# A change to a kernel

A Trainium2 kernel in raw Bass. Each change is traced through the code before it is run; then its result is given, and at the end why.

## The inputs

From the reference program:

~~~python
D_MODEL = 1024
BATCH = 1
SEQ = 256
DEPTH = 1
DILATED_PATTERNS = ((128, 1), (512, 4), (2048, 16))
N_GROUPS = len(DILATED_PATTERNS)
HEADS_PER_GROUP = 4
N_HEADS_A = N_GROUPS * HEADS_PER_GROUP
HEAD_DIM = 128
QKV_WIDTH = N_HEADS_A * HEAD_DIM
ATTN_OUT = HEADS_PER_GROUP * HEAD_DIM
CONV_DIM = D_MODEL
CONV_WIDTH = 31
D_FF = 2816
FFN_CONV_WIDTH = 3
N_BUCKETS = 32
MAX_DISTANCE = 2048
IN_WIDTH = 3 * QKV_WIDTH + 2 * CONV_DIM + 2 * D_MODEL
RMS_EPS = 1e-6
LN_EPS = 1e-5
NEG_INF = -1e30
CHUNK = 64
Q_BLOCK = 128
D_A = D_MODEL // 2
N_A = 64
H_A = D_A // N_A
LORA_W = max(32, int(round(1.8 * D_A ** 0.5 / 32)) * 32)
LORA_A = max(32, int(round(1.8 * D_A ** 0.5 / 32)) * 32)
LORA_G = max(32, int(round(0.6 * D_A ** 0.8 / 32)) * 32)
LNX_EPS = 64e-5
D_B = D_MODEL // 2
HD_B = 64
H_B = D_B // HD_B
D_FF_2 = ((8 * D_MODEL // 3 + 255) // 256) * 256
SHIFT_COLS = 3 * D_A + LORA_W + LORA_A + LORA_G
FOX_COLS = 3 * D_B + H_B
_drawn_inputs = setup_inputs
def setup_inputs(seed=0):
    out = dict(first_inputs(seed))
    for name, value in second_inputs(seed + 1).items():
        if name != "x":
            out[name + "_2"] = value
    return out
def setup_inputs(seed=0):
    import zlib
    import numpy as np
    out = dict(_drawn_inputs(seed))
    spreads = {}
    factors = {'b_gate': 7.942,
     'conv_ln_b': 3.286,
     'ffn_conv_b': 3.199,
     'ffn1_norm_2': 4.361,
     'mix_norm_2': 3.067,
     'rwkv_w_up_2': 8.0,
     'rwkv_a0_2': 8.0,
     'rwkv_k_k_2': 53.776,
     'rwkv_k_a_2': 6.026,
     'rwkv_lnx_g_2': 33.593,
     'rwkv_lnx_b_2': 64.0,
     'fox_f_bias_2': 2.793,
     'fox_q_norm_2': 8.0,
     'fox_k_norm_2': 8.0,
     'ffn2_norm_2': 4.808}
    for name, (base, spread) in spreads.items():
        noise = np.random.default_rng([zlib.crc32(name.encode()), seed]).standard_normal(out[name].shape)
        drawn = base * np.exp(spread * noise) if base else spread * noise
        out[name] = __import__('jax').numpy.asarray(drawn.astype(out[name].dtype))
    for name, factor in factors.items():
        out[name] = (out[name] * factor).astype(out[name].dtype)
    return out
~~~

## The kernel

This version passes the check below. Parts that the changes do not touch are left out, as marked.

~~~python
import math
from contextlib import ExitStack
import numpy as np
import concourse.bass as bass
from concourse import mybir
F32 = mybir.dt.float32
F32R = mybir.dt.float32r
ALU = mybir.AluOpType
ACT = mybir.ActivationFunctionType
AX = mybir.AxisListType
P = 128
T = 256
TT = T // P
D = 1024
NT = D // P
# ... lines 16 to 39 left out
RING = 3
CW = 2048
# ... lines 42 to 61 left out
        self.count = {}
    def value(self, name):
        return self.count.get(name, 0)
    def one(self, name):
        self.count[name] = self.count.get(name, 0) + 1
        return 1
def block_pair(nc, inp, out, scratch, shifted):
    ctx = ExitStack()
    with ctx:
        S = Signals(nc, ctx)
        def sb(name, shape, dt=F32):
            return ctx.enter_context(nc.sbuf_tensor(name, shape, dt))
        bank = [ctx.enter_context(nc.psum_tensor(f"bank{b}", [P, 512], F32)) for b in range(8)]
        raw = [sb(f"w_raw{s}", [P, CW]) for s in range(RING)]
        w_hi = [sb(f"w_hi{s}", [P, CW], F32R) for s in range(RING)]
# ... lines 77 to 87 stand in the diff
        def region(at, *shape):
            n = int(np.prod(shape))
            assert at + n <= ARENA
            v = arena[:, at:at + n]
            if len(shape) == 2:
                v = v.rearrange("p (a b) -> p a b", a=shape[0])
            if len(shape) == 3:
                v = v.rearrange("p (a b c) -> p a b c", a=shape[0], b=shape[1])
            return v
        def flat(v):
            return v.rearrange("p a b -> p (a b)")
        def pairs(b):
            return bank[b][:, :].rearrange("p (m t) -> p m t", m=2)
        def over(v, n):
            return v[:, None, :].to_broadcast([P, n, v.shape[1]])
        rows, staged = {}, []
        def stage(name, group, row, ap, lo=0):
            rows[name] = group * P + row
            staged.append((group, row, lo, ap))
        at = 0
# ... lines 108 to 114 left out
        at = 0
# ... lines 116 to 128 left out
        at = 2 * P
# ... lines 130 to 138 left out
        def col(name, t=0, lo=0, hi=P):
            return par[lo:hi, rows[name] + t:rows[name] + t + 1]
# ... lines 141 to 170 left out
        A_WO = len(chunks)
        for r in range(4):
            add((row_chunk(inp["w_out"], r), 0))
        A_END = len(chunks)
# ... lines 175 to 201 left out
        ffn_at = {}
# ... lines 203 to 205 left out
        B0 = len(chunks)
# ... lines 207 to 223 left out
        for r in range(4):
            add((row_chunk(inp["w_out_2"], r), 0))
        ffn_at[2] = feed_forward(lambda i: gate_source(2, i), lambda i: val_source(2, i),
# ... lines 227 to 233 stand in the diff
            landed.append(used[n % RING])
        q_t, k_t = region(0, GROUPS * HPG, T), region(3072, GROUPS * HPG, T)
# ... lines 236 to 243 left out
        gate_c = sq[:, :, :].rearrange("p q (m t) -> p (q m) t", m=2)
        mixed_a = region(3072, NT, T)
# ... lines 246 to 260 stand in the diff
        r_s, k_s, v_s = region(6144, HT, T), region(7168, HT, T), region(8192, HT, T)
# ... lines 262 to 267 left out
        early = region(17414, HT, T)
# ... lines 269 to 277 left out
        late, late_sq = region(4096, HT, T), region(5120, HT, T)
# ... lines 279 to 287 left out
        for n in [*range(A_PA), *range(B0, B_RP)]:
# ... lines 289 to 294 stand in the diff
        LEVELS = 5
        FUNITS = HT * TT
# ... lines 297 to 341 left out
        def ar_part(k):
# ... lines 343 to 350 stand in the diff
                else:
                    by_columns(n, n % RING, bank_of[n], fresh=fresh, midway=midway)
# ... lines 353 to 369 left out
            def turn_factors(src, b):
                for t in range(HT):
                    for tt in range(TT):
# ... lines 373 to 380 stand in the diff
            for t in range(HT):
# ... lines 382 to 585 left out
            for n in range(B_FP, ffn_at[2]):
                if n < B_WO:
                    r = n - B_FP
                    pe.wait_ge(S["f_out_lo"], FUNITS)
                    by_rows(n, n % RING, 4, Y_hi, Y_lo, HT + 2 * r, r == 0, r == 1)
# ... lines 591 to 598 stand in the diff
                    done = name
                    a.activation(flat(dst[:, 8 * f:8 * f + 8, :]), bank[b + f][:, :], ACT.Copy).then_inc(
# ... lines 601 to 760 left out
            v.tensor_scalar(nabs, z, -1.0, None, ALU.mult).then_inc(S["dve_step"], told.one("dve_step"))
# ... lines 762 to 796 left out
            v.tensor_scalar(z, z, 0.0, None, ALU.min).then_inc(S["dve_step"], told.one("dve_step"))
            dve.wait_ge(S["dve_step"], told.value("dve_step"))
            v.tensor_tensor(nabs, nabs, z, ALU.subtract).then_inc(S["dve_step"], told.one("dve_step"))
# ... lines 800 to 806 left out
                v.tensor_tensor(o, o, bank[4 + f][:, :], ALU.mult).then_inc(S["dve_step"], told.one("dve_step"))
# ... lines 808 to 813 left out
            v.tensor_tensor(flat(k_s), flat(k_s), flat(early), ALU.mult).then_inc(S["dve_step"], told.one("dve_step"))
            dve.wait_ge(S["dve_step"], told.value("dve_step"))
            v.tensor_tensor(flat(rate), flat(rate), flat(kk), ALU.mult).then_inc(S["dve_step"], told.one("dve_step"))
# ... lines 817 to 892 left out
                    v.tensor_tensor(state_t, state_t, src, ALU.add).then_inc(S["dve_step"], told.one("dve_step"))
# ... lines 894 to 992 left out
                        v.tensor_tensor(o, o, pairs(p), ALU.mult).then_inc(S["dve_step"], told.one("dve_step"))
# ... lines 994 to 999 left out
                    v.tensor_tensor(gb, gb, pairs(4 + p), ALU.mult).then_inc(S["dve_step"], told.one("dve_step"))
# ... lines 1001 to 1009 left out
        def _(sp):
            told = Count()
            def load(n, slot, parts):
# ... lines 1013 to 1016 left out
                elif n >= RING:
                    sp.wait_ge(S["w_lo"], n - (BY_POOL + 2))
                for src, c0 in parts:
# ... lines 1020 to 1026 stand in the diff
            for group, row, lo, ap in staged:
                if group > 0:
# ... lines 1029 to 1036 stand in the diff
                    sp.dma_start(out[0, t * P:(t + 1) * P, 512 * h:512 * (h + 1)],
                                 out_t[:, t, 512 * h:512 * (h + 1)]).then_inc(S["out_stored"], 16)
            sp.wait_ge(S["out_stored"], 16 * 2 * TT)
# ... lines 1040 to 1082 left out
            def split(n):
                pool.wait_ge(S["w_hi"], n + 1)
                g.tensor_tensor(w_lo[n % RING][:, :], raw[n % RING][:, :], w_hi[n % RING][:, :].bitcast(F32),
                                ALU.subtract).then_inc(S["w_lo_pool"], told.one("w_lo_pool"))
# ... lines 1087 to 1115 left out
        def _(act):
# ... lines 1117 to 1119 left out
            def split(n):
                if n >= TOTAL:
                    return
                slot = n % RING
                act.wait_ge(S[f"w_landed{slot}"], landed[n])
                if n > 2:
                    act.wait_ge(S["chunk_used"], n - 2)
                a.activation(w_hi[slot][:, :], raw[slot][:, :], ACT.Copy).then_inc(S["w_hi"], told.one("w_hi"))
            def square(p, source):
# ... lines 1129 to 1170 stand in the diff
                    n, c = ap.shape
# ... lines 1172 to 1178 stand in the diff
                def taps(side, i, done):
                    for m in range(2):
                        a.activation(acc[:, side, m, :], u_t[:, side, m * T:m * T + T], ACT.Identity,
                                     bias=tap_bias(side, i, m), scale=tap(side, i, m, 2)).then_inc(
# ... lines 1183 to 1290 left out
            for n in range(A_PA, A_END):
# ... lines 1292 to 1300 left out
                if n == A_WO - 1 or n == A_WO:
                    for p in (0, 1) if n < A_WO else (2, 3):
                        act.wait_ge(S["mixed"], p + 1)
                        a.activation(X_hi[:, 2 * p:2 * p + 2, :], mixed_a[:, 2 * p:2 * p + 2, :], ACT.Copy).then_inc(
                            S["mixed_hi"], told.one("mixed_hi"))
# ... lines 1306 to 1337 stand in the diff
                slot = n % RING
                dve.wait_ge(S["w_hi"], n + 1)
# ... lines 1340 to 1346 stand in the diff
                    v.reciprocal(rcol[:, 0:2], rcol[:, 2:4]).then_inc(S["rcol"], told.one("rcol"))
                    dve.wait_ge(S["rcol"], told.value("rcol"))
                    c = 0
                v.tensor_scalar(diag[:, 0, :], ident[:], rcol[:, c:c + 1], None, ALU.mult).then_inc(
                    S["dve_step"], told.one("dve_step"))
# ... lines 1352 to 1363 stand in the diff
                state["rstd"] += 1
                state["spread"] += 1
            def out_bank(n, dst, other=None):
                b = bank_of[n]
                dve.wait_ge(S["chunk_used"], n + 1)
# ... lines 1369 to 1412 stand in the diff
                def convolve(side, i, done, ready):
                    dve.wait_ge(S[ready], i * 2 + 2)
# ... lines 1415 to 1445 left out
                def low_part(i):
                    dve.wait_ge(S["f_ready"], told.value("f_ready"))
                    dve.wait_ge(S["f_hi"], before + i + 1)
                    y = slice(2 * (i % 2), 2 * (i % 2) + 2)
                    v.tensor_tensor(flat(Y_lo[:, y, :]), f_t, flat(Y_hi[:, y, :]).bitcast(F32),
                                    ALU.subtract).then_inc(S["f_lo"], told.one("f_lo"))
# ... lines 1452 to 1469 left out
                product(FPAIRS - 1)
# ... lines 1471 to 1489 stand in the diff
            dve.wait_ge(S["par_ready"], told.value("par_ready"))
# ... lines 1491 to 1594 left out
            for n in range(A_PA, A_END):
# ... lines 1596 to 1600 left out
                if n == A_AO + 1:
                    dve.wait_ge(S["gate_a"], NT)
                    dve.wait_ge(S["chunk_used"], A_PB)
                    for p in range(4):
                        v.tensor_tensor(mixed_a[:, 2 * p:2 * p + 2, :], gate_a[:, 2 * p:2 * p + 2, :],
                                        pairs(4 + p), ALU.mult).then_inc(S["attn_gated"], told.one("attn_gated"))
                    dve.wait_ge(S["gate_c"], NT)
                if n == A_WO - 1 or n == A_WO:
# ... lines 1609 to 1615 stand in the diff
                        v.tensor_tensor(gc, gc, pairs(p), ALU.mult).then_inc(S["dve_step"], told.one("dve_step"))
# ... lines 1617 to 1619 left out
                    for p in ps:
                        mp = mixed_a[:, 2 * p:2 * p + 2, :]
                        dve.wait_ge(S["mixed_hi"], p + 1)
                        v.tensor_tensor(X_lo[:, 2 * p:2 * p + 2, :], mp, X_hi[:, 2 * p:2 * p + 2, :].bitcast(F32),
# ... lines 1624 to 1651 stand in the diff
                elif isinstance(n, int) and n < BY_POOL:
                    pe.wait_ge(S["w_lo_pool"], n)
                else:
                    pe.wait_ge(S["w_lo"], n - (BY_POOL - 1))
            def three(o, w, x3, start=False, stop=False):
                (wh, wl), (xh, xl) = w, x3
# ... lines 1658 to 1667 stand in the diff
                        midway()
                    for m in range(2):
                        c = k * 256 + m * P
                        mm = three(bank[b][:, m * T:m * T + T], (w_hi[slot][:, c:c + P], w_lo[slot][:, c:c + P]),
                                   (hi[:, k, :], lo[:, k, :]), start=k == 0 and m == 0, stop=k == NT - 1)
                mm.then_inc(S["chunk_used"], told.one("chunk_used"))
                if fresh:
                    state["xg"] += 1
            def by_tokens(n, slot, b):
                split_ready(n)
                for k in range(NT):
                    wh, wl = (w[slot][:, k * 256:k * 256 + 256] for w in (w_hi, w_lo))
                    for t in range(TT):
                        xh, xl = (h[:, k, t * P:(t + 1) * P] for h in (X_hi, X_lo))
# ... lines 1682 to 1688 stand in the diff
                    steps = [(k, 2 * p + m) for p in range(4) for k in range(2) for m in range(2)]
                for at, (k, o) in enumerate(steps):
                    c = k * D + o * P
                    mm = three(bank[first_bank + o // 2][:, o % 2 * T:o % 2 * T + T],
                               (w_hi[slot][:, c:c + P], w_lo[slot][:, c:c + P]), (hi[:, k0 + k, :], lo[:, k0 + k, :]),
# ... lines 1694 to 1719 stand in the diff
                pe.wait_ge(S["diagonals"], state["diagonals"])
                for t in range(TT):
                    mm = pe.matmul(bank[3][:, t * P:t * P + P], ones[:, :], diag[:, t, :], start=True, stop=True)
                mm.then_inc(S["spread"], told.one("spread"))
# ... lines 1724 to 1731 stand in the diff
                        pe.wait_ge(S["gate_read"], i + before)
                    by_columns(at + 2, (b0 + 2) % RING, 2 * (1 - parity))
                    if first and i == 0:
                        pe.wait_ge(S["rstd"], state["rstd"])
                    else:
# ... lines 1737 to 1760 stand in the diff
            for n in range(A_GA):
                b = bank_of[n]
# ... lines 1763 to 1779 stand in the diff
                                       stop=True)
# ... lines 1781 to 1834 left out
            for n in range(A_PA, A_END):
# ... lines 1836 to 1846 left out
                elif n < A_WO:
                    r = n - A_PB
                    pe.wait_ge(S["silu_lo"], 2 + r + 1)
                    by_rows(n, n % RING, 0, X_hi, X_lo, 4 + 2 * r, False, r == 1, final=r == 1)
# ... lines 1851 to 1877 stand in the diff
    import concourse.bacc as _bacc
# ... lines 1879 to 1893 left out
~~~

## The check

Each version is built for the chip and then run in the instruction-level simulator with its race detector on. The run must end, and the outputs must be finite and agree with the reference within bounds. A version can fail by a data race, a semaphore race, a deadlock, NaN or inf, wrong values, a read of memory that it has not written, or a refusal by the build. The simulator fills memory that was never written with NaN and refuses most reads of bytes that still belong to an earlier tile.

## Change 1, to the kernel above

~~~diff
--- before.py
+++ after.py
@@ -77,11 +77,12 @@
         w_lo = [sb(f"w_lo{s}", [P, CW], F32R) for s in range(RING)]
         X_hi, X_lo = sb("X_hi", [P, NT, T], F32R), sb("X_lo", [P, NT, T], F32R)
         Y_hi, Y_lo = sb("Y_hi", [P, NT, T], F32R), sb("Y_lo", [P, NT, T], F32R)
-        x = sb("x", [P, NT, T])
+        x = sb("x", [P, TT, D])
         sq = sb("sq", [P, 4, 512])
         ident, ones, head_ones = sb("ident", [P, P]), sb("ones", [P, P]), sb("head_ones", [P, P])
         par = sb("par", [P, 5 * P])
         eps = sb("eps", [P, 4])
+        stat = sb("stat", [P, 18])
         rcol, rstd, diag = sb("rcol", [P, 4]), sb("rstd", [P, T]), sb("diag", [P, TT, P])
         ARENA = 18700
         arena = sb("arena", [P, ARENA])
@@ -227,7 +228,8 @@
                                  lambda i: down_source(2, i))
         TOTAL = len(chunks)
         BY_POOL = A_GA
-        LAYER_ENDS = (A_WO, A_END, ffn_at[1], B0, ffn_at[2], TOTAL)
+        HALF_FIRST = (B0, ffn_at[2])
+        TOKEN_ENDS = (A_END, ffn_at[1], B0, ffn_at[2], TOTAL)
         landed, used = [], [0] * RING
         for n, parts in enumerate(chunks):
             used[n % RING] += 16 * len(parts)
@@ -246,15 +248,14 @@
         onehot = region(13568, T)
         table = region(13568 + 256, GROUPS, 384)
         heads = region(13568 + 1408, 16)
-        x_in = region(0, TT, D)
         par_in = region(2048, 5, P)
         u_t = region(0, 2, 2 * T)
         acc = region(1024, 2, 2, T)
         act_t, f_t = region(2048, 2 * T), region(2560, 2 * T)
-        xg = region(4096, NT, T)
+        token_gain = region(8192, D)
         out_t = region(6144, TT, D)
         glu = region(3072, 2, 2, 2 * T)
-        gained = region(6144, 4, 2 * T)
+        gained = region(6144, TT, D)
         ar = region(0, NCH * HT, 2 * CHUNK)
         bonus, g_out = region(2048, HT, T), region(3072, HT, T)
         b_dec, k_dec = region(4096, HT, T), region(5120, HT, T)
@@ -289,6 +290,14 @@
             bank_of[n] = n % 3
             times[n % 3] += 1
             reads[n] = times[n % 3]
+        def turned_place(f, ends):
+            early, late = (2, 3), (4, 5)
+            if ends == B0:
+                early, late = (1, 3), (4, 6)
+            if ends in (0, ffn_at[2]):
+                early, late = (4, 5), (6, 7)
+            c = f % 4 // 2 * T
+            return bank[(early, late)[f // 4][f % 2]][:, c:c + T]
         def all_read(before):
             return [max([0] + [reads[n] for n in reads if n < before and bank_of[n] == b]) for b in range(3)]
         EXP_HALF = math.exp(-0.5)
@@ -343,8 +352,8 @@
             return ar.rearrange("p (c t) (k s) -> p t c k s", c=NCH, k=2)[:, :, :, k, :]
         def head(v, h, *rest):
             return v[(slice(HD * h, HD * (h + 1)), *rest)]
-        def pe_mixer(told, pe, state, by_columns, by_tokens, by_rows, sum_squares, spread):
-            def columns(n, fresh=False, tokens=False, midway=None):
+        def pe_mixer(told, pe, state, by_columns, by_tokens, by_rows, rows_to_tokens, turn_late_half, spread):
+            def columns(n, fresh=None, tokens=False, midway=None):
                 pe.wait_ge(S[f"bank{bank_of[n]}_read"], reads[n] - 1)
                 if tokens:
                     by_tokens(n, n % RING, bank_of[n])
@@ -373,8 +382,7 @@
                         mm = pe.transpose(bank[b + t // 2][:, t % 2 * T + tt * P:t % 2 * T + (tt + 1) * P],
                                           src[:, 2 * tt + t // 2, t % 2 * P:(t % 2 + 1) * P], ident[:])
                 mm.then_inc(S["factors_turned"], told.one("factors_turned"))
-            columns(B0, fresh=True)
-            sum_squares()
+            columns(B0, fresh=turn_late_half)
             columns(B0 + 1, midway=spread)
             pe.wait_ge(S["lora_landed"], 64)
             pe.wait_ge(S["lora_act"], 3)
@@ -591,8 +599,8 @@
                 else:
                     r = n - B_WO
                     pe.wait_ge(S["mixed_lo"], 4 + r + 1)
-                    by_rows(n, n % RING, 0, X_hi, X_lo, 2 * r, r == 0, r == 3, final=r == 3)
-        def act_mixer(told, act, a, split, square, root, spread, state):
+                    rows_to_tokens(n, n % RING, (X_hi, X_lo), 2 * r, r == 0, ffn_at[2] if r == 3 else None, base=0)
+        def act_mixer(told, act, a, split, spread, state):
             def copies(ready, count, dst, b, name):
                 act.wait_ge(S[ready], count)
                 for f in range(2):
@@ -1020,7 +1028,7 @@
                     k, c = src.shape[1], src.shape[2]
                     dst = raw[slot][:, :].rearrange("p (k c) -> p k c", k=k)[:, :, c0:c0 + c]
                     sp.dma_start(dst, src).then_inc(S[f"w_landed{slot}"], 16)
-            sp.dma_start(x_in, inp["x"].rearrange("a (t p) d -> p (a t) d", p=P)).then_inc(S["x_landed"], 16)
+            sp.dma_start(x[:, :, :], inp["x"].rearrange("a (t p) d -> p (a t) d", p=P)).then_inc(S["x_landed"], 16)
             for n in range(RING):
                 load(n, n % RING, chunks[n])
             sp.wait_ge(S["par_cleared"], 1)
@@ -1029,8 +1037,14 @@
                     n, c = ap.shape
                     sp.dma_start(par_in[row:row + n, group, lo:lo + c], ap).then_inc(S["rest_landed"], 16)
             sp.dma_start(heads[0:BUCKETS, 0:GROUPS * HPG], inp["rel_bias"]).then_inc(S["rel_landed"], 16)
+            gains = {A_WO: inp["norm_mix_post"][0, :], ffn_at[0] + 12: inp["norm_ffn_post"][0, :],
+                     ffn_at[2] + 12: inp["final_norm_2"]}
             for n in range(RING, TOTAL):
                 load(n, n % RING, chunks[n])
+                if n in gains:
+                    gain = gains[n]
+                    sp.dma_start(token_gain, bass.AP(gain.tensor, gain.offset, [[0, P], [1, D]])).then_inc(
+                        S["gain_landed"], 16)
             for t in range(TT):
                 for h in range(2):
                     sp.wait_ge(S["out_low" if h == 0 else "out_high"], t + 1)
@@ -1129,42 +1143,53 @@
                 if 4 * state["norm"] + p - 3 > 0:
                     act.wait_ge(S["sq_used"], 4 * state["norm"] + p - 3)
                 a.activation(sq[:, p, :], source, ACT.Square).then_inc(S["sq_ready"], told.one("sq_ready"))
-            def root(e):
+            def root_mean(t, halves, root, signal):
+                half, mean, whole = (stat[:, c + t:c + t + 1] for c in (0, 2, 4))
+                for h, (source, ready, count) in enumerate(halves):
+                    act.wait_ge(S[ready], count)
+                    a.activation(sq[:, h, :], source, ACT.Square, accum_out=half if h == 0 else whole).then_inc(
+                        S["half_squared"], told.one("half_squared"))
+                    act.wait_ge(S["half_squared"], told.value("half_squared"))
+                    if h == 0:
+                        a.activation(mean, half, ACT.Identity, bias=eps[:, 0:1], scale=1.0 / D).then_inc(
+                            S["act_step"], told.one("act_step"))
+                        act.wait_ge(S["act_step"], told.value("act_step"))
+                a.activation(root, whole, ACT.Sqrt, bias=mean, scale=1.0 / D).then_inc(S[signal], told.one(signal))
+            def tile_ready(last, t, h):
+                at = 2 * h + t if last in HALF_FIRST else 2 * t + h
+                if at == 3:
+                    return "chunk_used", last
+                return "tile_summed", 3 * TOKEN_ENDS.index(last) + at + 1
+            def token_root(t, ready):
+                root_mean(t, [(x[:, t, 512 * h:512 * (h + 1)], *ready(t, h)) for h in range(2)],
+                          rcol[:, 2 + t:3 + t], "column")
+            def root_table():
                 a.activation(small[:, 61:62], ones[:, 0:1], ACT.Sqrt)
-                act.wait_ge(S["sq_used"], 4 * state["norm"] + 4)
-                a.activation(rcol[:, 2:4], bank[3][:, 256:258], ACT.Sqrt, bias=eps[:, e:e + 1],
-                             scale=1.0 / D).then_inc(S["column"], told.one("column"))
-                act.wait_ge(S["column"], told.value("column"))
-                state["norm"] += 1
             def spread():
                 state["spread"] += 1
                 act.wait_ge(S["spread"], state["spread"])
                 a.activation(rstd[:], bank[3][:, 0:T], ACT.Copy).then_inc(S["rstd"], told.one("rstd"))
                 act.wait_ge(S["rstd"], told.value("rstd"))
-            def x_scaled(gain, ahead, first=False):
-                for p in range(4):
-                    act.wait_ge(S["x_updated"], 4 * state["upd"] + p + 1)
-                    for t in (2 * p, 2 * p + 1):
-                        a.activation(X_hi[:, t, :], x[:, t, :], ACT.Copy, scale=col(gain, t)).then_inc(
-                            S["xg_hi"], told.one("xg_hi"))
-                if first:
-                    split(1)
-                    act.wait_ge(S["constants"], 1)
-                for p in range(4):
-                    square(p, flat(x[:, 2 * p:2 * p + 2, :]))
+            def high_part(f, gain, ends):
+                act.wait_ge(S["x_turned"], state["upd"] * NT + f // 4 * 4 + 2 * (f % 2) + 2)
+                if f % 4 >= 2:
+                    act.wait_ge(S["xg_lo"], state["upd"] * NT + f - 2 + 1)
+                a.activation(X_hi[:, f, :], turned_place(f, ends), ACT.Copy, scale=col(gain, f)).then_inc(
+                    S["xg_hi"], told.one("xg_hi"))
+            def x_scaled(gain, ends, ahead):
+                for f in range(NT):
+                    high_part(f, gain, ends)
+                first = 4 * state["upd"] - 4
+                for t in range(TT):
+                    token_root(t, lambda t, h: ("x_updated", first + (2 * h + t if ends in HALF_FIRST else 2 * t + h) + 1))
                 state["upd"] += 1
-                root(0)
                 split(ahead)
                 spread()
             def post_norm(last):
-                for p in range(4):
-                    if p < 3:
-                        act.wait_ge(S["pair_summed"], 3 * LAYER_ENDS.index(last) + p + 1)
-                    else:
-                        act.wait_ge(S["chunk_used"], last)
-                    square(p, bank[4 + p][:, :])
-                root(0)
-                state["spread"] += 1
+                root_table()
+                for t in range(TT):
+                    root_mean(t, [(bank[4 + 2 * t + h][:, :], *tile_ready(last, t, h)) for h in range(2)],
+                              stat[:, 6 + t:7 + t], "post_root")
             act.wait_ge(S["par_cleared"], 1)
             for group, row, lo, ap in staged:
                 if group == 0:
@@ -1172,7 +1197,16 @@
                     act.dma_start(par_in[row:row + n, group, lo:lo + c], ap).then_inc(S["par_landed"], 16)
             split(0)
             act.wait_ge(S["par_ready"], 1)
-            x_scaled("norm_mix_pre", 2, first=True)
+            for f in range(NT):
+                high_part(f, "norm_mix_pre", 0)
+            state["upd"] += 1
+            split(1)
+            act.wait_ge(S["constants"], 1)
+            root_table()
+            for t in range(TT):
+                token_root(t, lambda t, h: ("x_landed", 16))
+            split(2)
+            spread()
             def feed(k):
                 b0, before = ffn_at[k], FPAIRS * state["ffn"]
                 state["ffn"] += 1
@@ -1306,32 +1340,31 @@
                 if A_WO - 1 <= n < A_END - 1:
                     split(n + 3)
             post_norm(A_END)
-            x_scaled("norm_ffn_pre", ffn_at[0] + 2)
+            x_scaled("norm_ffn_pre", A_END, ffn_at[0] + 2)
             feed(0)
             post_norm(ffn_at[1])
-            x_scaled("ffn1_norm_2", ffn_at[1] + 2)
+            x_scaled("ffn1_norm_2", ffn_at[1], ffn_at[1] + 2)
             feed(1)
-            x_scaled("mix_norm_2", B0 + 2)
-            act_mixer(told, act, a, split, square, root, spread, state)
-            x_scaled("ffn2_norm_2", ffn_at[2] + 2)
+            root_table()
+            x_scaled("mix_norm_2", B0, B0 + 2)
+            act_mixer(told, act, a, split, spread, state)
+            root_table()
+            x_scaled("ffn2_norm_2", ffn_at[2], ffn_at[2] + 2)
             feed(2)
-            for p in range(4):
-                act.wait_ge(S["x_updated"], 4 * state["upd"] + p + 1)
-                square(p, flat(x[:, 2 * p:2 * p + 2, :]))
-                for t in (2 * p, 2 * p + 1):
-                    a.activation(xg[:, t, :], x[:, t, :], ACT.Copy, scale=col("final_norm_2", t)).then_inc(
-                        S["xf_ready"], told.one("xf_ready"))
-            root(0)
-            act.wait_ge(S["rcol_final"], 1)
+            root_table()
             for t in range(TT):
-                act.wait_ge(S["high_back"], t + 1)
-                a.activation(out_t[:, t, 512:1024], bank[(2, 4)[t]][:, :], ACT.Copy, scale=rcol[:, t:t + 1]).then_inc(
-                    S["out_high"], told.one("out_high"))
+                root_mean(t, [(x[:, t, 512 * h:512 * (h + 1)], "x_updated", 16 + 2 * t + h + 1) for h in range(2)],
+                          stat[:, 6 + t:7 + t], "post_root")
+            for t in range(TT):
+                act.wait_ge(S["token_rstd"], t + 1)
+                act.wait_ge(S["y_gained"], 8 + 2 * t + 2)
+                o = out_t[:, t, 512:1024]
+                a.activation(o, o, ACT.Copy, scale=stat[:, 8 + t:9 + t]).then_inc(S["out_high"], told.one("out_high"))
         @block.vector
         def _(dve):
             told = Count()
             v = nc.vector
-            state = {"column": 0, "rstd": 0, "spread": 0, "xg": 0, "ffn": 0}
+            state = {"column": 0, "rstd": 0, "spread": 0, "xg": 0, "ffn": 0, "squared": 0}
             def split(n):
                 if n < BY_POOL or n >= TOTAL:
                     return
@@ -1340,7 +1373,7 @@
                 v.tensor_tensor(w_lo[slot][:, :], raw[slot][:, :], w_hi[slot][:, :].bitcast(F32),
                                 ALU.subtract).then_inc(S["w_lo"], told.one("w_lo"))
             def diagonals(invert=True):
-                state["column"] += 1
+                state["column"] += TT
                 dve.wait_ge(S["column"], state["column"])
                 c = 2
                 if invert:
@@ -1352,12 +1385,11 @@
                 v.tensor_scalar(diag[:, 1, :], ident[:], rcol[:, c + 1:c + 2], None, ALU.mult).then_inc(
                     S["diagonals"], told.one("diagonals"))
                 dve.wait_ge(S["diagonals"], told.value("diagonals"))
-            def x_low_pair(p, gain):
-                for t in (2 * p, 2 * p + 1):
-                    dve.wait_ge(S["xg_hi"], state["xg"] * NT + t + 1)
-                    v.scalar_tensor_tensor(out=X_lo[:, t, :], in0=x[:, t, :], scalar=col(gain, t),
-                                           in1=X_hi[:, t, :].bitcast(F32), op0=ALU.mult,
-                                           op1=ALU.subtract).then_inc(S["xg_lo"], told.one("xg_lo"))
+            def low_part(f, gain, ends):
+                dve.wait_ge(S["xg_hi"], state["xg"] * NT + f + 1)
+                v.scalar_tensor_tensor(out=X_lo[:, f, :], in0=turned_place(f, ends), scalar=col(gain, f),
+                                       in1=X_hi[:, f, :].bitcast(F32), op0=ALU.mult, op1=ALU.subtract).then_inc(
+                    S["xg_lo"], told.one("xg_lo"))
             def x_norm():
                 state["xg"] += 1
                 diagonals()
@@ -1369,44 +1401,51 @@
                 dve.wait_ge(S["rstd"], state["rstd"])
                 v.tensor_tensor(dst, pairs(b), over(rstd[:], 2), ALU.mult).then_inc(S[f"bank{b}_read"], 1)
                 dve.wait_ge(S[f"bank{b}_read"], reads[n])
-            def post_norm(gain, norms_before, next_gain):
-                for p in range(4):
-                    dve.wait_ge(S["sq_ready"], 4 * norms_before + p + 1)
-                    for m in range(2):
-                        v.tensor_scalar(gained[:, p, m * T:m * T + T], bank[4 + p][:, m * T:m * T + T],
-                                        col(gain, 2 * p + m), None, ALU.mult).then_inc(
-                            S["dve_step"], told.one("dve_step"))
-                diagonals()
-                state["spread"] += 1
-                dve.wait_ge(S["spread"], state["spread"])
-                for p in range(4):
-                    v.tensor_tensor(pairs(4 + p), gained[:, p, :].rearrange("p (m t) -> p m t", m=2),
-                                    over(bank[3][:, 0:T], 2), ALU.mult).then_inc(
+            def post_norm(last, next_gain):
+                e = TOKEN_ENDS.index(last)
+                dve.wait_ge(S["gain_landed"], 16 * (e + 1))
+                for t in range(TT):
+                    for h in range(2):
+                        c = slice(512 * h, 512 * (h + 1))
+                        dve.wait_ge(S["half_squared"], 4 * state["squared"] + 2 * t + h + 1)
+                        v.tensor_tensor(gained[:, t, c], bank[4 + 2 * t + h][:, :], token_gain[:, c], ALU.mult).then_inc(
+                            S["y_gained"], told.one("y_gained"))
+                    dve.wait_ge(S["post_root"], 2 * e + t + 1)
+                    v.reciprocal(stat[:, 8 + t:9 + t], stat[:, 6 + t:7 + t]).then_inc(
                         S["dve_step"], told.one("dve_step"))
                     dve.wait_ge(S["dve_step"], told.value("dve_step"))
-                    xp = flat(x[:, 2 * p:2 * p + 2, :])
-                    v.tensor_tensor(xp, xp, bank[4 + p][:, :], ALU.add).then_inc(
-                        S["x_updated"], told.one("x_updated"))
-                    dve.wait_ge(S["x_updated"], told.value("x_updated"))
-                    if p:
-                        x_low_pair(p - 1, next_gain)
-                x_low_pair(3, next_gain)
+                    dve.wait_ge(S["y_gained"], told.value("y_gained"))
+                    for h in range(2):
+                        c = slice(512 * h, 512 * (h + 1))
+                        v.scalar_tensor_tensor(out=x[:, t, c], in0=gained[:, t, c], scalar=stat[:, 8 + t:9 + t],
+                                               in1=x[:, t, c], op0=ALU.mult, op1=ALU.add).then_inc(
+                            S["x_updated"], told.one("x_updated"))
+                state["squared"] += 2
+                for f in range(NT):
+                    low_part(f, next_gain, last)
                 x_norm()
-            def residual(last, scale, next_gain=None, first_bank=4):
-                for p in range(4):
-                    if p < 3:
-                        dve.wait_ge(S["pair_summed"], 3 * LAYER_ENDS.index(last) + p + 1)
-                    else:
-                        dve.wait_ge(S["chunk_used"], last)
-                    xp = flat(x[:, 2 * p:2 * p + 2, :])
-                    v.scalar_tensor_tensor(out=xp, in0=bank[first_bank + p][:, :], scalar=scale, in1=xp,
-                                           op0=ALU.mult, op1=ALU.add).then_inc(S["x_updated"], told.one("x_updated"))
-                    dve.wait_ge(S["x_updated"], told.value("x_updated"))
-                    if p and next_gain:
-                        x_low_pair(p - 1, next_gain)
-                if next_gain:
-                    x_low_pair(3, next_gain)
-                    x_norm()
+            def residual_tile(last, scale, t, h, base=4):
+                at = 2 * h + t if last in HALF_FIRST else 2 * t + h
+                if at < 3:
+                    dve.wait_ge(S["tile_summed"], 3 * TOKEN_ENDS.index(last) + at + 1)
+                else:
+                    dve.wait_ge(S["chunk_used"], last)
+                o = x[:, t, 512 * h:512 * (h + 1)]
+                v.scalar_tensor_tensor(out=o, in0=bank[base + 2 * t + h][:, :], scalar=scale, in1=o, op0=ALU.mult,
+                                       op1=ALU.add).then_inc(S["x_updated"], told.one("x_updated"))
+            def residual(last, scale, next_gain, base=4):
+                residual_tile(last, scale, 0, 0, base)
+                residual_tile(last, scale, 1, 0, base)
+                low_part(0, next_gain, last)
+                low_part(1, next_gain, last)
+                residual_tile(last, scale, 0, 1, base)
+                low_part(2, next_gain, last)
+                low_part(3, next_gain, last)
+                residual_tile(last, scale, 1, 1, base)
+                for f in range(4, NT):
+                    low_part(f, next_gain, last)
+                state["squared"] += 1
+                x_norm()
             def feed(k):
                 b0, before = ffn_at[k], FPAIRS * state["ffn"]
                 state["ffn"] += 1
@@ -1471,19 +1510,15 @@
                 low_part(FPAIRS - 1)
                 split(b0 + 33)
                 split(b0 + 34)
-            for b in range(4):
-                dve.wait_ge(S["x_turned"], b + 1)
-                v.tensor_copy(flat(x[:, 2 * b:2 * b + 2, :]), bank[4 + b][:, :]).then_inc(
-                    S["x_updated"], told.one("x_updated"))
             dve.wait_ge(S["par_turned"], 1)
             v.tensor_copy(par[:, 0:P], bank[0][:, 0:P]).then_inc(S["par_ready"], told.one("par_ready"))
-            dve.wait_ge(S["x_updated"], told.value("x_updated"))
             dve.wait_ge(S["par_ready"], told.value("par_ready"))
             dve.wait_ge(S["w_hi"], 1)
             v.tensor_tensor(w_lo[0][:, :], raw[0][:, :], w_hi[0][:, :].bitcast(F32), ALU.subtract).then_inc(
                 S["w_lo_first"], told.one("w_lo_first"))
-            for p in range(4):
-                x_low_pair(p, "norm_mix_pre")
+            for f in range(NT):
+                low_part(f, "norm_mix_pre", 0)
+            state["squared"] += 1
             x_norm()
             dve.wait_ge(S["par_turned"], 2)
             v.tensor_copy(par[:, P:5 * P], bank[7][:, :]).then_inc(S["par_ready"], told.one("par_ready"))
@@ -1609,7 +1644,7 @@
                     ps = (0, 1) if n < A_WO else (2, 3)
                     for p in ps:
                         if p < 3:
-                            dve.wait_ge(S["pair_summed"], 3 * LAYER_ENDS.index(A_WO) + p + 1)
+                            dve.wait_ge(S["pair_summed"], p + 1)
                         else:
                             dve.wait_ge(S["chunk_used"], A_WO)
                         gc, mp = gate_c[:, 2 * p:2 * p + 2, :], mixed_a[:, 2 * p:2 * p + 2, :]
@@ -1624,28 +1659,34 @@
                                         ALU.subtract).then_inc(S["mixed_lo"], told.one("mixed_lo"))
                 if A_WO - 1 <= n < A_END - 1:
                     split(n + 3)
-            post_norm("norm_mix_post", 2, "norm_ffn_pre")
+            post_norm(A_END, "norm_ffn_pre")
             feed(0)
-            post_norm("norm_ffn_post", 4, "ffn1_norm_2")
+            post_norm(ffn_at[1], "ffn1_norm_2")
             feed(1)
             residual(B0, 0.5, "mix_norm_2")
             dve_mixer(told, dve, v, split, diagonals, out_bank, state)
-            residual(ffn_at[2], 1.0, "ffn2_norm_2", first_bank=0)
+            residual(ffn_at[2], 1.0, "ffn2_norm_2", base=0)
             feed(2)
-            residual(TOTAL, 0.5)
-            state["column"] += 1
-            dve.wait_ge(S["column"], state["column"])
-            v.reciprocal(rcol[:, 0:2], rcol[:, 2:4]).then_inc(S["rcol_final"], told.one("rcol_final"))
-            dve.wait_ge(S["rcol_final"], 1)
+            dve.wait_ge(S["gain_landed"], 48)
             for t in range(TT):
-                dve.wait_ge(S["low_back"], t + 1)
-                v.tensor_scalar(out_t[:, t, 0:512], bank[t][:, :], rcol[:, t:t + 1], None, ALU.mult).then_inc(
+                for h in range(2):
+                    residual_tile(TOTAL, 0.5, t, h)
+                    dve.wait_ge(S["x_updated"], told.value("x_updated"))
+                    c = slice(512 * h, 512 * (h + 1))
+                    v.tensor_tensor(out_t[:, t, c], x[:, t, c], token_gain[:, c], ALU.mult).then_inc(
+                        S["y_gained"], told.one("y_gained"))
+                dve.wait_ge(S["post_root"], 4 + t + 1)
+                v.reciprocal(stat[:, 8 + t:9 + t], stat[:, 6 + t:7 + t]).then_inc(
+                    S["token_rstd"], told.one("token_rstd"))
+                dve.wait_ge(S["token_rstd"], t + 1)
+                dve.wait_ge(S["y_gained"], 8 + 2 * t + 1)
+                o = out_t[:, t, 0:512]
+                v.tensor_scalar(o, o, stat[:, 8 + t:9 + t], None, ALU.mult).then_inc(
                     S["out_low"], told.one("out_low"))
         @block.tensor
         def _(pe):
             told = Count()
-            state = {"norm": 0, "xg": 0, "diagonals": 0, "rstd": 0, "ffn": 0}
-            AFTER_PAIRS, AFTER_RESIDUAL = (8, 12), (9, 13)
+            state = {"norm": 0, "xg": 0, "diagonals": 0, "rstd": 0, "ffn": 0, "ends": 0}
             def split_ready(n):
                 if isinstance(n, int) and n == 0:
                     pe.wait_ge(S["w_lo_first"], 1)
@@ -1658,10 +1699,12 @@
                 pe.matmul(o, wh, xh, start=start, stop=False, skip_group_check=True)
                 pe.matmul(o, wh, xl, start=False, stop=False, skip_group_check=True)
                 return pe.matmul(o, wl, xh, start=False, stop=stop, skip_group_check=True)
-            def by_columns(n, slot, b, source=None, fresh=False, midway=None):
+            def by_columns(n, slot, b, fresh=None, midway=None):
                 split_ready(n)
-                hi, lo = source or (X_hi, X_lo)
+                hi, lo = X_hi, X_lo
                 for k in range(NT):
+                    if fresh and k == 2:
+                        fresh()
                     if fresh:
                         pe.wait_ge(S["xg_lo"], state["xg"] * NT + k + 1)
                     if midway and k == 3:
@@ -1682,7 +1725,7 @@
                         mm = three(bank[b][:, t * T:t * T + T], (xh, xl), (wh, wl), start=k == 0 and t == 0,
                                    stop=k == NT - 1)
                 mm.then_inc(S["chunk_used"], told.one("chunk_used"))
-            def by_rows(n, slot, first_bank, hi, lo, k0, first, last, final=False, sums=()):
+            def by_rows(n, slot, first_bank, hi, lo, k0, first, last, final=False):
                 split_ready(n)
                 steps = [(k, o) for k in range(2) for o in range(NT)]
                 if final:
@@ -1694,26 +1737,57 @@
                                start=first and k == 0 and o % 2 == 0, stop=last and k == 1)
                     if final and at in (3, 7, 11):
                         mm.then_inc(S["pair_summed"], 1)
-                    if sums and at in sums:
-                        sum_pair(sums.index(at))
                 mm.then_inc(S["chunk_used"], told.one("chunk_used"))
-                if sums == AFTER_PAIRS:
-                    sum_pair(2)
-                    sum_pair(3)
-            def sum_pair(p):
-                if p == 0 and state["rstd"] > 0:
-                    pe.wait_ge(S["rstd"], state["rstd"])
-                pe.wait_ge(S["sq_ready"], 4 * state["norm"] + p + 1)
-                for m in range(2):
+            def turn(f, t, ends):
+                return pe.transpose(turned_place(f, ends)[:, t * P:(t + 1) * P], x[:, t, f * P:(f + 1) * P], ident[:])
+            def by_bank(h):
+                return [4 * h + f for f in (0, 2, 1, 3)]
+            def turn_half(h, ends):
+                for f in by_bank(h):
                     for t in range(TT):
-                        mm = pe.matmul(bank[3][:, 256 + t:257 + t], sq[:, p, m * T + t * P:m * T + t * P + P],
-                                       ones[:, 0:1], start=p == 0 and m == 0 and t == 0,
-                                       stop=p == 3 and m == 1, skip_group_check=True)
-                mm.then_inc(S["sq_used"], told.one("sq_used"))
-                state["norm"] += p == 3
-            def sum_squares():
-                for p in range(4):
-                    sum_pair(p)
+                        mm = turn(f, t, ends)
+                    mm.then_inc(S["x_turned"], told.one("x_turned"))
+            def turn_early_half(ends):
+                pe.wait_ge(S["x_updated"], 4 * TOKEN_ENDS.index(ends) + 2)
+                turn_half(0, ends)
+            def turn_late_half():
+                if state["ends"] in HALF_FIRST:
+                    pe.wait_ge(S["x_updated"], 4 * TOKEN_ENDS.index(state["ends"]) + 4)
+                    turn_half(1, state["ends"])
+            def turn_by_tokens(ends):
+                before = 4 * TOKEN_ENDS.index(ends)
+                for h in range(2):
+                    pe.wait_ge(S["x_updated"], before + h + 1)
+                    for f in by_bank(h):
+                        turn(f, 0, ends)
+                for h in range(2):
+                    pe.wait_ge(S["x_updated"], before + 2 + h + 1)
+                    for f in by_bank(h):
+                        turn(f, 1, ends).then_inc(S["x_turned"], told.one("x_turned"))
+            def rows_to_tokens(n, slot, both, k0, first, ends=None, base=4):
+                split_ready(n)
+                hi, lo = both
+                tiles = [(t, h) for t in range(TT) for h in range(2)]
+                if ends in HALF_FIRST:
+                    tiles = [(t, h) for h in range(2) for t in range(TT)]
+                steps = [(k, t, h) for k in range(2) for t, h in tiles] if ends is None else [
+                    (k, t, h) for t, h in tiles for k in range(2)]
+                for at, (k, t, h) in enumerate(steps):
+                    o = bank[base + 2 * t + h][:, :]
+                    c = k * D + 512 * h
+                    yh, yl = (y[:, k0 + k, t * P:(t + 1) * P] for y in (hi, lo))
+                    wh, wl = (w[slot][:, c:c + 512] for w in (w_hi, w_lo))
+                    last = ends is not None and k == 1
+                    pe.matmul(o, yh, wh, start=first and k == 0, stop=False, skip_group_check=True)
+                    pe.matmul(o, yl, wh, start=False, stop=False, skip_group_check=True)
+                    mm = pe.matmul(o, yh, wl, start=False, stop=last, skip_group_check=True)
+                    if last and at < 7:
+                        mm.then_inc(S["tile_summed"], told.one("tile_summed"))
+                    if ends in HALF_FIRST and at == 5:
+                        turn_early_half(ends)
+                mm.then_inc(S["chunk_used"], told.one("chunk_used"))
+                if ends is not None:
+                    state["ends"] = ends
             def spread(copied=True):
                 state["diagonals"] += 1
                 state["rstd"] += copied
@@ -1724,8 +1798,7 @@
             def feed(k):
                 b0, before = ffn_at[k], FPAIRS * state["ffn"]
                 state["ffn"] += 1
-                by_columns(b0, b0 % RING, 0, fresh=True)
-                sum_squares()
+                by_columns(b0, b0 % RING, 0, fresh=turn_late_half)
                 by_columns(b0 + 1, (b0 + 1) % RING, 1, midway=spread)
                 def body(i, at, parity, first=False):
                     if not first or i == 1:
@@ -1737,24 +1810,18 @@
                         pe.wait_ge(S["val_read"], i + before)
                     by_columns(at + 3, b0 % RING, 2 * (1 - parity) + 1)
                     pe.wait_ge(S["f_lo"], i + (before + 1))
-                    by_rows(at + 4, (b0 + 1) % RING, 4, Y_hi, Y_lo, 2 * parity, first and i == 0, False)
+                    rows_to_tokens(at + 4, (b0 + 1) % RING, (Y_hi, Y_lo), 2 * parity, first and i == 0)
                 body(0, b0, 0, first=True)
                 body(1, b0 + 3, 1, first=True)
                 with pe.Fori(1, (FPAIRS - 1) // 2) as h:
                     for parity in range(2):
                         body(h * 2 + parity, h * 6 + (b0 + 3 * parity), parity)
                 pe.wait_ge(S["f_lo"], before + FPAIRS)
-                by_rows(b0 + 32, (b0 + 32) % RING, 4, Y_hi, Y_lo, 0, False, True, final=True, sums=(AFTER_PAIRS, (), AFTER_RESIDUAL)[k])
-            def post_norm():
-                spread(False)
+                rows_to_tokens(b0 + 32, (b0 + 32) % RING, (Y_hi, Y_lo), 0, False, ends=(ffn_at[1], B0, TOTAL)[k])
             pe.wait_ge(S["ident_ready"], 1)
             pe.wait_ge(S["x_landed"], 16)
-            for b in range(4):
-                for m in range(2):
-                    for t in range(TT):
-                        mm = pe.transpose(bank[4 + b][:, m * T + t * P:m * T + t * P + P],
-                                          x_in[:, t, (2 * b + m) * P:(2 * b + m + 1) * P], ident[:])
-                mm.then_inc(S["x_turned"], told.one("x_turned"))
+            for h in range(2):
+                turn_half(h, 0)
             pe.wait_ge(S["par_landed"], 16 * sum(group == 0 for group, _, _, _ in staged))
             pe.transpose(bank[0][:, 0:P], par_in[:, 0, :], ident[:]).then_inc(S["par_turned"], told.one("par_turned"))
             pe.wait_ge(S["par_ready"], 1)
@@ -1763,17 +1830,16 @@
                 if reads[n] - 1 > 0:
                     pe.wait_ge(S[f"bank{b}_read"], reads[n] - 1)
                 if n < A_QKV + 12:
-                    by_columns(n, n % RING, b, fresh=n == 0, midway=spread if n == 1 else None)
+                    by_columns(n, n % RING, b, fresh=turn_late_half if n == 0 else None, midway=spread if n == 1 else None)
                 else:
                     by_tokens(n, n % RING, b)
                 if n == 0:
-                    sum_squares()
-                    pe.wait_ge(S["x_updated"], 4)
                     pe.wait_ge(S["rest_landed"], 16 * sum(group > 0 for group, _, _, _ in staged))
                     for group in range(1, 5):
                         mm = pe.transpose(bank[7][:, (group - 1) * P:group * P], par_in[:, group, :], ident[:])
                     mm.then_inc(S["par_turned"], told.one("par_turned"))
                     pe.wait_ge(S["rel_landed"], 16)
+                    pe.wait_ge(S["constants"], 1)
                     for g in range(GROUPS):
                         mm = pe.matmul(bank[6 - g // 2][0:HPG, g % 2 * T:g % 2 * T + T],
                                        heads[0:BUCKETS, g * HPG:g * HPG + HPG], onehot[0:BUCKETS, :], start=True,
@@ -1851,27 +1917,13 @@
                 else:
                     r = n - A_WO
                     pe.wait_ge(S["mixed_lo"], r + 1)
-                    by_rows(n, n % RING, 4, X_hi, X_lo, 2 * r, r == 0, r == 3, final=r == 3,
-                            sums=AFTER_PAIRS if r == 3 else ())
-            post_norm()
+                    rows_to_tokens(n, n % RING, (X_hi, X_lo), 2 * r, r == 0, A_END if r == 3 else None)
+            turn_by_tokens(A_END)
             feed(0)
-            post_norm()
+            turn_by_tokens(ffn_at[1])
             feed(1)
-            pe_mixer(told, pe, state, by_columns, by_tokens, by_rows, sum_squares, spread)
+            pe_mixer(told, pe, state, by_columns, by_tokens, by_rows, rows_to_tokens, turn_late_half, spread)
             feed(2)
-            def token_rows(t, h, tiles):
-                for f in tiles:
-                    mm = pe.transpose(bank[((0, 2), (1, 4))[t][h]][:, f * P:(f + 1) * P],
-                                      xg[:, 4 * h + f, t * P:(t + 1) * P], ident[:])
-                return mm
-            pe.wait_ge(S["xf_ready"], 4)
-            for t in range(TT):
-                token_rows(t, 0, range(4)).then_inc(S["low_back"], told.one("low_back"))
-            sum_pair(2)
-            sum_pair(3)
-            pe.wait_ge(S["xf_ready"], NT)
-            for t in range(TT):
-                token_rows(t, 1, range(4)).then_inc(S["high_back"], told.one("high_back"))
 _OUTS = [((1, 256, 1024), 'float32')]
 def kernel(**inputs):
     import numpy as _np
~~~

### Trace

1. The hunks, in order.
- `x` becomes `[P, TT, D]` and `stat` `[P, 18]` is added.
- `HALF_FIRST` and `TOKEN_ENDS` replace `LAYER_ENDS`.
- `x_in` and `xg` go; `token_gain = region(8192, D)` arrives and `gained` is reshaped.
- `turned_place` assigns PSUM banks to the turned x.
- `pe_mixer` gets new parameters and `act_mixer` loses `square` and `root`; `columns(B0)` takes `fresh=turn_late_half`.
- SP loads x directly and three gains (`gain_landed`).
- ACT gets `root_mean`, `token_root`, `high_part`, and new `x_scaled`, `post_norm` and ending.
- DVE gets `low_part`, `post_norm`, `residual_tile`, a new ending, and `state["column"] += TT`.
- PE gets `turn*` and `rows_to_tokens`; `sum_pair`, `sum_squares` and the output transposes go.

2. Counts of `x_updated`. The initial four increments are gone. Each end now adds four: `post_norm` 2×2, `residual` 4. `TOKEN_ENDS.index` gives 0 to 4, so bases are 0, 4, 8, 12, 16. ACT's `first = 4 * state["upd"] - 4` is 0 at `upd` 1 and 12 at `upd` 4. The ending uses 16. These agree.

3. `tile_summed` increments where `last and at < 7`, so at 1, 3, 5: three per end. The fourth tile uses `chunk_used` ≥ `last`. For B0 the order is (0,0), (1,0), (0,1), (1,1), and `at = 2 * h + t` matches. For A_END it is `2 * t + h`, matching too.

4. `half_squared` rises four per norm. ACT's order is initial, post A_END, pre, post, pre. DVE has `squared` 1 at the first `post_norm` (waits 5 to 8) and 3 at the second (13 to 16). These match. `post_root` is 2 per post norm, so the ending waits 5 and 6. `y_gained` is 8 before the ending, then 9 to 12; ACT waits 10 and 12, which cover both halves.

5. Do ACT and DVE meet in one bank through `turned_place`? Features 0 and 2 share a bank, as do 1 and 3. `by_bank` writes 0, 2, 1, 3, and `high_part` waits for 2, 4, 2, 4, so a bank is full before it is read. `high_part(2)` waits `xg_lo` ≥ `upd*8 + 1`, the finish of `low_part(0)`; `high_part(3)` waits for `low_part(1)`. `low_part(2)` follows `xg_hi` 3, while ACT is at most in the other bank. The Trainium skill's PSUM page says reads against reads collide in a bank and quadrant; the line `if f % 4 >= 2` prevents that here.

6. Early turn for B0: the last chunk writes banks 4 to 7 and the turn at step 5 writes banks 1 and 3. The feed's last pair used 0 and 1 and the previous pair 2 and 3; both were consumed before `f_lo` reached `before + FPAIRS`. The late turn writes 4 and 6, after `x_updated` +4. The widths suggest A_END 44 (34 column chunks and 2+2+2+4 row chunks), with two feeds of 33 giving B0 110, `n % 3` 2, so `columns(B0)` avoids bank 1. The intermediate constants are left out, so this count is an inference.

7. At `ffn_at[2]`, `base=0` puts tiles in banks 0 to 3 and turns in 4, 5, 6, 7. `feed(2)` writes bank 0 only after `xg_lo` +1, which follows `x_turned`, which follows `x_updated` +2; tile (0,0) in bank 0 is read by then. Bank 1 and the spread's bank 3 come after the late half's wait for all four tiles.

8. Could this lock? PE at step 5 waits for `x_updated` +2. DVE needs only tiles one and two for that, both signalled at steps 1 and 3. DVE's third tile needs the step 5 increment, issued before `turn_early_half`. The fourth needs `chunk_used`, issued after PE's turn. PE at k 0 and 1 needs `low_part(0)` and `low_part(1)`, both placed before the third tile. At k 2 it turns the late half and sets `x_turned`. Nothing cyclic. For A_END `turn_late_half` does nothing and `turn_by_tokens` has supplied all features.

9. `turn_by_tokens` writes late features into banks 4 and 5 for token tile 0. Its wait `before + 2` follows DVE's waits on `y_gained` and `post_root`, so both readers of 4 and 5 have finished. The second token tile waits for +4.

10. X_hi overwritten early? At `ffn_at[2]` the last chunk still reads X_hi 6 and 7; `high_part` 0 to 3 writes only 0 to 3. Features 4 to 7 wait for the late turn, issued after that chunk.

11. `token_gain` covers 8192 to 9215, clear of `gained` and `out_t` at 6144 to 8191. The second and third gain loads follow `load` of chunk b0+12, which waits for a DVE split of b0+9 made inside that feed, after the earlier readers (and the mixer's `v_s`). The first follows `load(A_WO)`, which needs the split of A_WO−3; that split's `w_hi` waited for the chunk three before. Earlier tenants of that range in phase A stand in omitted lines.

12. Operands: `stat` columns 0 to 9 are written before read (`half`, `mean`, `whole`, root, reciprocal). `root_mean` waits on `half_squared` and `act_step` before using the accumulators. `eps` and `ones` follow `constants` ≥ 1, now waited before `root_table`; PE also waits for it before `onehot`. The transposes are fp32 within one bank of 512 columns. Each `rows_to_tokens` tile has its own bank, so `start` clears no other group.

13. `diagonals` now expects two `column` increments per call. Each printed call follows one `token_root` loop of two increments: the initial one, two after post norms, two after residuals. The parameter `invert` hints at another caller, perhaps in the convolution norm. The caller and its signal, if any, are left out, as is any use of `square`; no printed line shows a mismatch.

14. Weighing: the riskiest new access is the paired ACT and DVE reading of turned features in one PSUM bank, closed by `act.wait_ge(S["xg_lo"], state["upd"] * NT + f - 2 + 1)`. The remaining doubt is the `column` count in omitted lines, which would hang. The printed lines support a pass.

Verdict before the run: it passes the check (chance of passing: 71 in 100).

### Result

The version passed the check. It also gave the right result on a Trainium2 chip.

## Why change 1 passed

A near version failed with a data race:

~~~text
PsumBankConflict: PSUM bank conflict (core 0): PE WRITE(bank6) and the earlier Activation READ(bank6) both use PSUM bank 6, partitions 0-31, and nothing orders them: the earlier instruction is Activation instruction #167 and engine PE is only synchronized with Activation instructions through #166.
Prior Instruction I-1014 : ACT Activation wait:S[tile_summed]>=3 out=[dt.float32@sq_set:[[2048, 128], [1, 512]], dt.float32@stat_set+1:[[18, 128], [1, 1]]] in=[dt.float32@bank6_set:[[512, 128], [1, 512]], 0, 1, 0] func=ActivationFunctionType.Square  update:S[half_squared]++1
[cut]
~~~

From that version to this one:

~~~diff
--- before.py
+++ after.py
@@ -292,7 +292,11 @@
             reads[n] = times[n % 3]
         def turned_place(f, ends):
-            spread_over = ((4, 5), (6, 7)) if ends in (0, ffn_at[2]) else ((2, 3), (4, 6))
+            early, late = (2, 3), (4, 5)
+            if ends == B0:
+                early, late = (1, 3), (4, 6)
+            if ends in (0, ffn_at[2]):
+                early, late = (4, 5), (6, 7)
             c = f % 4 // 2 * T
-            return bank[spread_over[f // 4][f % 2]][:, c:c + T]
+            return bank[(early, late)[f // 4][f % 2]][:, c:c + T]
         def all_read(before):
             return [max([0] + [reads[n] for n in reads if n < before and bank_of[n] == b]) for b in range(3)]
@@ -1168,5 +1172,5 @@
                 act.wait_ge(S["rstd"], told.value("rstd"))
             def high_part(f, gain, ends):
-                act.wait_ge(S["x_turned"], state["upd"] * NT + f + 1)
+                act.wait_ge(S["x_turned"], state["upd"] * NT + f // 4 * 4 + 2 * (f % 2) + 2)
                 if f % 4 >= 2:
                     act.wait_ge(S["xg_lo"], state["upd"] * NT + f - 2 + 1)
@@ -1737,6 +1741,8 @@
             def turn(f, t, ends):
                 return pe.transpose(turned_place(f, ends)[:, t * P:(t + 1) * P], x[:, t, f * P:(f + 1) * P], ident[:])
+            def by_bank(h):
+                return [4 * h + f for f in (0, 2, 1, 3)]
             def turn_half(h, ends):
-                for f in range(4 * h, 4 * h + 4):
+                for f in by_bank(h):
                     for t in range(TT):
                         mm = turn(f, t, ends)
@@ -1753,9 +1759,9 @@
                 for h in range(2):
                     pe.wait_ge(S["x_updated"], before + h + 1)
-                    for f in range(4 * h, 4 * h + 4):
+                    for f in by_bank(h):
                         turn(f, 0, ends)
                 for h in range(2):
                     pe.wait_ge(S["x_updated"], before + 2 + h + 1)
-                    for f in range(4 * h, 4 * h + 4):
+                    for f in by_bank(h):
                         turn(f, 1, ends).then_inc(S["x_turned"], told.one("x_turned"))
             def rows_to_tokens(n, slot, both, k0, first, ends=None, base=4):
~~~

The likeliest break was `turn_by_tokens(A_END)`. It writes the turned features of token tile 0 while tile 1's sums are still being read from banks 6 and 7. Before the late features PE waits only for `before + h + 1`, that is +2, when tile 0 alone has been updated.

Here `early, late = (2, 3), (4, 5)` keeps those writes in banks 4 and 5, tile 0's own sums. The second `x_updated` follows DVE's waits on `y_gained` and `post_root`, so ACT's squares and DVE's products from both banks have finished.

The near version used `((2, 3), (4, 6))` at this end. Its message names ACT's Square of bank 6 with `wait:S[tile_summed]>=3`, the value `tile_ready` gives for A_END with t=1, h=0, in bank 4+2. PE's write of the odd late features into bank 6 had only been ordered with ACT through #166; the Square is #167.

The rule is in the message: accesses by two engines to one bank and partitions need an order. The Trainium skill's PSUM page says the same per bank and quadrant.

The new feature order and `high_part`'s changed wait keep ACT from reading a bank while PE still writes its other half. No printed message shows that fault; not run on its own.

The trace in hindsight. Step 9 decided it: it shows that banks 4 and 5 are read out before the late features of tile 0 are written. Step 14 ranks the paired ACT and DVE reads highest, which step 5 closes properly, but the near run failed at step 9's place.

One statement is false and one is too narrow. Step 9: "The second token tile waits for +4"; the early features wait for +3 and only the late ones for +4. The early ones go to banks 2 and 3, so the finding stands. Step 5's "at most in the other bank" is too narrow: where all eight features are already turned, ACT can be as far as features 4 and 5 during `low_part(2)`. Those lie in the late banks, and `high_part(6)` waits for `low_part(4)`, so no bank is shared.

Step 6's chunk count, step 11's earlier users of the gain range and step 13's other `diagonals` callers rested on left-out lines. The pass settles that no fault the check detects arose from them. It does not confirm the count of 44.

To carry over. When a change reuses PSUM banks of a result that is consumed tile by tile, map each new write to the tile that owns the bank and check that the semaphore value waited for covers every engine's reads of that tile, the squares included.
